# A change to a kernel

A Trainium2 kernel in Tile. Each change is traced through the code before it is run; then its result is given, and at the end why.

## The inputs

From the reference program:

~~~python
D_MODEL = 1024
BATCH = 1
SEQ = 256
DEPTH = 2
N_A_LAYERS = DEPTH // 2
N_B_LAYERS = DEPTH - N_A_LAYERS
LRU_WIDTH = 1280
LRU_BLOCK = 256
LRU_HEADS = LRU_WIDTH // LRU_BLOCK
CONV_WIDTH = 4
LRU_C = 8.0
N_HEADS = 8
N_KV_HEADS = 4
HEAD_DIM = 128
KV_GROUP = N_HEADS // N_KV_HEADS
MOBA_BLOCK = 256
MOBA_TOPK = 3
Q_CHUNK = 16
REL_BUCKETS = 32
REL_MAX_DIST = 128
D_FF = -(-8 * D_MODEL // (3 * 256)) * 256
RMS_EPS = 1e-6
NEG_INF = -1e30
N_META = 16
CHUNK = 128
PAD = CHUNK - N_META
EPS = 1e-6
CONV_A_WIDTH = D_MODEL
CONV_A_K = 3
SSD_HEAD_DIM = 64
SSD_HEADS = D_MODEL // SSD_HEAD_DIM
SSD_INNER = SSD_HEADS * SSD_HEAD_DIM
SSD_GROUPS = 4
SSD_STATE = 128
SSD_CONV_K = 4
SSD_CONV_DIM = SSD_INNER + 2 * SSD_GROUPS * SSD_STATE
RET_HEADS = 4
RET_QK_DIM = 256
RET_V_DIM = D_MODEL // RET_HEADS
RET_WIDTH = RET_HEADS * RET_V_DIM
ROPE_BASE = 10000.0
SB_HEADS = 8
SB_HEAD_DIM = D_MODEL // SB_HEADS
SB_WIDTH = SB_HEADS * SB_HEAD_DIM
N_BRANCH = 4
BRANCH_WIDTH = D_MODEL
def setup_inputs(seed=0):
    out = dict(first_inputs(seed))
    for name, value in second_inputs(seed + 1).items():
        if name != "x":
            out[name + "_2"] = value
    return out
def setup_inputs(seed=0):
    import zlib
    import numpy as np
    out = dict(_drawn_inputs(seed))
    spreads = {}
    factors = {'norm_mix': 4.208,
     'norm_ffn': 3.295,
     'lru_b_gates': 8.0,
     'kv_mod_b': 3.901,
     'kv_norm': 8.0,
     'ssd_conv_b_2': 2.855,
     'ssd_norm_2': 3.995,
     'norm_ffn_post_2': 3.164}
    for name, (base, spread) in spreads.items():
        noise = np.random.default_rng([zlib.crc32(name.encode()), seed]).standard_normal(out[name].shape)
        drawn = base * np.exp(spread * noise) if base else spread * noise
        out[name] = __import__('jax').numpy.asarray(drawn.astype(out[name].dtype))
    for name, factor in factors.items():
        out[name] = (out[name] * factor).astype(out[name].dtype)
    return out
~~~

## The kernel

This version passes the check below. Parts that the changes do not touch are left out, as marked.

~~~python
import math
from collections import deque
from contextlib import ExitStack
import numpy as np
import concourse.bass as bass
import concourse.tile as tile
from concourse import mybir
F32 = mybir.dt.float32
F32R = mybir.dt.float32r
AF = mybir.ActivationFunctionType
OP = mybir.AluOpType
AX = mybir.AxisListType
P = 128
D = 1024
KT = D // P
S = 256
NM = 16
T = S + NM
LW = 1280
LT = LW // P
DFF = 2816
FT = DFF // P
EPS = 1e-6
# ... lines 24 to 29 stand in the diff
O_Z, O_XBC, O_DT = 3072, 4096, 6144
O_RQ, O_RK, O_RV, O_RG = 6160, 7184, 8208, 9232
O_SQ, O_SK, O_SV, O_G = 10256, 11280, 12304, 13328
N_BLOCKS = 8 * 20 + 40 + 80 + 528 + 64 * 3 + 528 + 2 * (104 * 8 + 256 + 256 + 64 + 528)
COLS = {}
# ... lines 35 to 44 left out
        COLS[name] = (n, w)
        n += w
    return n
NCOL = _col_layout()
CONSTS = {}
# ... lines 50 to 62 left out
def _consts():
# ... lines 64 to 72 left out
    for s0, m, c0, n, t0 in SEG:
# ... lines 74 to 89 left out
    i = np.arange(512)
    dist = 255 - i
    oh = np.zeros((33, 512), np.float32)
    oh[_t5_bucket(dist)[:256], i[:256]] = 1.0
# ... lines 94 to 102 stand in the diff
        self.blocks = []
        self.nhalf = -(-N_BLOCKS // HB)
        self.raw, self.his, self.nconv = {}, {}, 0
        self.ndma = 0
# ... lines 107 to 118 stand in the diff
        nc = self.nc
        while self.nconv <= min(h, self.nhalf - 1):
            i = self.nconv
            self._dma_to(i)
# ... lines 123 to 130 stand in the diff
        i = len(self.blocks)
        h, o = divmod(i, HB)
        n = len(entries)
        assert o + n <= HB
# ... lines 135 to 139 left out
        hi, lo = self.his[h]
        return hi[:, o:o + n].rearrange("p a b -> p (a b)"), lo[:, o:o + n].rearrange("p a b -> p (a b)")
    def tick(self, n):
        b = self.cnt
# ... lines 144 to 150 stand in the diff
            self.gens.append(self.wait.popleft())
        for g in list(self.gens):
# ... lines 153 to 156 left out
    def start(self):
        while self.wait:
            self.step()
    def room(self, n):
        while len(self.gens) + len(self.wait) > n:
# ... lines 162 to 164 left out
    def mmps(self):
        return self.ps.tile([P, 512], F32, name="mm", tag="mm", bufs=5)
    def axps(self):
        return self.ps.tile([P, 512], F32, name="ax", tag="ax", bufs=3)
    def t272(self):
        return self.tp.tile([P, T], F32, name="t272", tag="t272", bufs=8)
    def col(self, name, i=0, n=1):
        o, w = COLS[name]
        return self.cols[:, o + i:o + i + n]
    def mm3(self, out, wh, wl, xh, xl, start, stop, **k):
        mm = self.nc.tensor.matmul
        mm(out, lhsT=wh, rhs=xh, start=start, stop=False, **k)
        mm(out, lhsT=wh, rhs=xl, start=False, stop=False, **k)
        mm(out, lhsT=wl, rhs=xh, start=False, stop=stop, **k)
    def split(self, hi, lo, src, scale=None):
        nc = self.nc
        if scale is None:
            nc.scalar.activation(hi, src, AF.Copy)
            nc.vector.tensor_sub(lo, src, hi.bitcast(F32))
        else:
            nc.scalar.activation(hi, src, AF.Copy, scale=scale)
            nc.vector.scalar_tensor_tensor(lo, src, scale, hi.bitcast(F32), op0=OP.mult, op1=OP.subtract)
    def pairA(self, n=T):
        t = self.pa.tile([P, 2, KT, T], F32R, name="pA", tag="A", bufs=self.na)
        return _Pair(lambda k, t=t: t[:, 0, k, :n], lambda k, t=t: t[:, 1, k, :n])
    def lin(self, X, nk, tiles, evac, group=1, c0=0, n=T):
# ... lines 191 to 204 stand in the diff
        pss = [self.mmps() for _ in tts]
        for k in range(KT):
            wh, wl = self.take([(name, ix, k * P, q0 + j * P) for j in range(4)])
            for ps, (t0, m) in zip(pss, tts):
                self._v3(ps[:m], X, k, t0, m, wh, wl)
            self.tick(4)
        for i, (ps, (t0, m)) in enumerate(zip(pss, tts)):
# ... lines 212 to 218 left out
    def ss_add(self, acc, src, first, n):
        nc = self.nc
        if first:
            nc.scalar.activation(acc[:, :n], src, AF.Square)
# ... lines 223 to 235 stand in the diff
    def softplus(self, out, x, n, rows=P):
        nc = self.nc
        e, d, q = (self.t272()[:rows, :n] for _ in range(3))
        nc.scalar.activation(e, x, AF.Abs)
        nc.scalar.activation(e, e, AF.Exp, scale=-1.0)
# ... lines 241 to 244 left out
        nc.vector.tensor_scalar(q, d, 2.0 / 17, 2.0 / 15, op0=OP.mult, op1=OP.add)
        for j in (13, 11, 9, 7, 5, 3, 1):
            nc.vector.tensor_mul(q, q, d)
            nc.vector.tensor_scalar(q, q, 2.0 / j, None, op0=OP.add)
# ... lines 249 to 256 stand in the diff
    def mod_tile(self):
# ... lines 258 to 268 stand in the diff
            self.mod_tile()
    def mod_vec(self, i, name, j):
        self.mod_upto(i + 8)
        t = self.p1.tile([P, 8], F32, name=f"mv{i}", bufs=1)
        self.nc.vector.tensor_add(t, self.mods[:, i:i + 8], self.col(name, j, 8))
        return t
    def mod_scale(self, i, name, j, norm):
# ... lines 276 to 284 stand in the diff
            nc.scalar.activation(X.hi(k), t[:, :S], AF.Identity, bias=shift[:, k:k + 1])
            nc.vector.scalar_tensor_tensor(X.lo(k), t[:, :S], shift[:, k:k + 1], X.hi(k).bitcast(F32),
                                           op0=OP.add, op1=OP.subtract)
    def ffn(self, X, gname, gix, uname, uix, uoff, dname, dix, evac, c0, n):
# ... lines 289 to 291 left out
        def part(k):
            if k < 16:
                B = A1 if k < 8 else A2
# ... lines 295 to 297 left out
        tiles = []
# ... lines 299 to 302 left out
        def ev(i, ps):
            j = i // 2
            if i % 2 == 0:
                t = self.t272()
                nc.scalar.activation(t[:, :n], ps, AF.Silu)
                keep[j] = t
            else:
                t = keep.pop(j)
                nc.vector.tensor_mul(t[:, :n], ps, t[:, :n])
                self.split(H.hi(j)[:, c0:c0 + n], H.lo(j)[:, c0:c0 + n], t[:, :n])
        self.lin(X, KT, tiles, ev, 4, c0, n)
        self.lin(H, FT, [(dname, dix, 0, j * P) for j in range(KT)], evac, 4, c0, n)
    def run(self, stop=None):
# ... lines 316 to 322 stand in the diff
            self.pa, self.pv = pool("a"), pool("v")
            self.dp = pool("d", space=bass.MemoryType.DRAM)
            self.na = 3
            self.x = self.cp.tile([P, KT, T], F32, name="x")
            nc.sync.dma_start(self.x[:, :, NM:], a["xT"])
            self.cols = self.cp.tile([P, NCOL], F32, name="cols")
# ... lines 329 to 336 stand in the diff
                return
# ... lines 338 to 355 stand in the diff
        cc = lambda n: K[:, CONSTS[n][0]:CONSTS[n][0] + CONSTS[n][1]]
        def keep(n, dt, name):
# ... lines 358 to 367 stand in the diff
        self.identr = keep("ident", F32R, "identr")
# ... lines 369 to 376 left out
        self.one = one
        self.oner = self.cp.tile([P, P], F32R, name="oner")
        nc.scalar.activation(self.oner, one, AF.Copy)
        self.nonr = self.cp.tile([P, P], F32R, name="nonr")
        nc.scalar.activation(self.nonr, one, AF.Copy, scale=-1.0)
        self.zr = self.cp.tile([P, P], F32R, name="zr")
# ... lines 383 to 405 stand in the diff
        x = self.x
        acc = self.cp.tile([P, T], F32, name="acc")
        self.acc = acc
# ... lines 409 to 423 stand in the diff
            return
# ... lines 425 to 427 left out
        r = self.rstd(acc, S)
# ... lines 429 to 441 stand in the diff
            nc.vector.scalar_tensor_tensor(x[:, k, NM:], x[:, k, NM:], self.col("fin", k), r[:, :S],
                                           op0=OP.mult, op1=OP.mult)
    def res_evac(self, g, n=S):
        nc, x, acc = self.nc, self.x, self.acc
        def ev(j, ps):
            nc.vector.scalar_tensor_tensor(x[:, j, NM:], ps, g[:, j:j + 1], x[:, j, NM:], op0=OP.mult, op1=OP.add)
# ... lines 448 to 458 stand in the diff
            if j == 0:
# ... lines 460 to 468 stand in the diff
        else:
            nc.scalar.activation(t, ps, AF.Identity, scale=taps[-1], bias=bias)
# ... lines 471 to 477 stand in the diff
        sp = pl.tile([P, LT], F32, name="sp")
# ... lines 479 to 485 stand in the diff
        tv = pl.tile([P, 12, S], F32, name="lruV")
        tm = pl.tile([P, 1, S], F32, name="lm")
        A = lambda j: ta[:, j]
        XI = lambda j: tv[:, j]
# ... lines 490 to 502 stand in the diff
            def ev(i, ps):
                j = 2 * h + i % 2
                t = self.t272()[:, :S]
# ... lines 506 to 524 stand in the diff
        Y1 = self.pairA(S)
        v = self.pv.tile([P, 2, 6, T], F32R, name="ly", tag="V", bufs=1)
# ... lines 527 to 550 stand in the diff
                 lambda j, ps: self.split(KP[:, 0, j], KP[:, 1, j], ps), 4, 0, S)
        self.vproj(Xk, [(0, P), (P, P)], "w_kv", (), 512,
                   lambda i, t0, m, ps: self.split(V[:, 0, i], V[:, 1, i], ps))
        sh = self.mod_vec(64, "mod_b1", 0)
        sc = self.mod_scale(72, "mod_b1", 8, "nmix1")
        X = self.pairA(S)
        self.modulated(X, r, sc, sh)
        O = self.pairA(S)
        scale = float(P ** -0.5)
        bias = {h: self.bias_read(pl, h) for h in range(2)}
# ... lines 561 to 596 left out
        def ev(h, ps):
            self.room(4)
            q = pl.tile([P, 2, S], F32R, name="q1", bufs=5)
            self.split(q[:, 0], q[:, 1], ps, scale)
            self.wait.append(head(h, q))
# ... lines 602 to 605 left out
    def part2(self, stop):
        nc, p2 = self.nc, self.p2
# ... lines 608 to 614 left out
        for q in (0, 32):
            nc.scalar.activation(self.G[q:q + 16], self.one[q:q + 16, 0:1].to_broadcast([16, T]), AF.Copy)
            nc.vector.memset(self.R[q + 64:q + 80], 1.0)
# ... lines 618 to 653 stand in the diff
        Yd = self.sb(X, l)
# ... lines 655 to 661 left out
        self.branch(X, Yc, l, 2, c0, n, False, None)
# ... lines 663 to 698 stand in the diff
        if hf == 0:
            return self.pv.tile([P, 2, 3, 512], F32R, name="vt", tag="V", bufs=1)
        return self.pa.tile([P, 2, 3, 512], F32R, name="va", tag="A", bufs=self.na)
    def qtile(self):
        return self.p2.tile([P, 2, T], F32R, name="qt", tag="q", bufs=4)
    def t432(self, tag, dt):
        return self.p2.tile([P, NSEG], dt, name="t432" + tag, tag="s" + tag, bufs=2)
    TT = ((0, 128), (128, 128), (256, 16))
    def seg3(self, ps, a, b):
        for s0, m, c0, n, t0 in SEG:
            self.mm3(ps[:m, c0:c0 + n], a[:, 0, s0:s0 + m], a[:, 1, s0:s0 + m], b[:, 0, t0:], b[:, 1, t0:],
                     False, False, skip_group_check=True)
    def pv3(self, out, m, vs, ph, pl):
        mm = self.nc.tensor.matmul
        for i, (s0, k, c0, n, t0) in enumerate(SEG):
            vh, vl = vs(i, k)
            h, lo = ph[:k, c0:c0 + n], pl[:k, c0:c0 + n]
            mm(out[:m, t0:T], lhsT=vh, rhs=h, start=i == 0, stop=False)
            mm(out[:m, t0:T], lhsT=vh, rhs=lo, start=False, stop=False)
# ... lines 718 to 723 stand in the diff
        def head(h, q, k, V, e0):
            ps = self.axps()
# ... lines 726 to 749 left out
            self.split(hi, lo, w)
            yield
            yield
# ... lines 753 to 767 stand in the diff
        nc, p2 = self.nc, self.p2
        mm = nc.tensor.matmul
        Y = _Pair(None, None)
        ps = self.mmps()
# ... lines 772 to 794 left out
        pf = p2.tile([P, KT, T], F32, name="pre", tag="pre", bufs=1)
        pre = lambda kt: pf[:, kt]
        ms = p2.tile([P, T], F32, name="ms", tag="ms", bufs=1)
        sqh = {}
        xd = self.pv.tile([P, 2, 2, 3, 256], F32R, name="xd", tag="V", bufs=1)
        scr = self.pa.tile([P, 2, 768 + NSEG], F32, name="scr", tag="A", bufs=self.na)
        def group(g, xs, zs, bq, cq):
# ... lines 802 to 841 left out
            for j in range(4):
# ... lines 843 to 855 left out
                self.split(hi, lo, t)
                if pend is not None:
                    tail(*pend)
                pend = (j, hi, lo)
# ... lines 860 to 868 stand in the diff
            self.start()
            bq, cq = self.qtile(), self.qtile()
# ... lines 871 to 889 stand in the diff
        s = self.t272()
        nc.scalar.activation(s, src, AF.Square)
# ... lines 892 to 902 stand in the diff
            yield
        yield
# ... lines 905 to 911 stand in the diff
        yield
        yield
        for g in range(4):
            pr = self.axps()
            for i in range(2):
                mm(pr[:, :T], lhsT=self.oner[32 * g:32 * g + 1], rhs=rr[32 * g:32 * g + 1, i], start=i == 0, stop=i == 1)
            for kt in (2 * g, 2 * g + 1):
                u = self.t272()
                if w is None:
                    nc.vector.tensor_mul(u, pre(kt), pr[:, :T])
                else:
                    nc.vector.scalar_tensor_tensor(u, pre(kt), self.col(w, kt), pr[:, :T], op0=OP.mult, op1=OP.mult)
                self.split(Y.hi(kt), Y.lo(kt), u)
                yield
    def ret(self, X, l):
        nc, p2 = self.nc, self.p2
        mm = nc.tensor.matmul
        Y = _Pair(None, None)
        pf = p2.tile([P, KT, T], F32, name="pre", tag="pre", bufs=1)
        pre = lambda kt: pf[:, kt]
        ms = p2.tile([P, T], F32, name="ms", tag="ms", bufs=1)
        sqh = {}
# ... lines 934 to 957 left out
        for hf in range(2):
# ... lines 959 to 969 left out
            for h in range(2 * hf, 2 * hf + 2):
                qs, ks = [], []
                gs = p2.tile([P, 2, T], F32, name="zs", tag="zs", bufs=2)
# ... lines 973 to 979 stand in the diff
                    nc.vector.tensor_mul(b, ps, self.sin)
                    hold[i % 2] = (a, b)
                    if i % 2:
                        self.start()
# ... lines 984 to 998 stand in the diff
        Y = self.pairA()
        hold = {}
        def ev(i, ps):
            j = i // 3
            if i % 3 == 0:
                hold["c"] = self.t272()
                nc.scalar.activation(hold["c"], ps, AF.Copy)
# ... lines 1006 to 1012 stand in the diff
                self.split(Y.hi(j), Y.lo(j), v)
        tiles = []
        for j in range(KT):
            for o in (O_AC, O_AX, O_AB):
                tiles.append(("w_in_2", (l,), 0, o + j * P))
# ... lines 1018 to 1021 left out
def _layout(inp, blocks):
# ... lines 1023 to 1044 left out
    put("lcw", _tiles(inp["lru_conv_w"][0]))
    put("lcb", _tiles(inp["lru_conv_b"][0]))
    put("lbg", _tiles(inp["lru_b_gates"][0]))
    put("lam", _tiles(inp["lru_lambda"][0]))
# ... lines 1049 to 1061 stand in the diff
    wdt = np.stack([w[:, O_DT:O_DT + 16].reshape(KT, P, 16).transpose(1, 0, 2) for w in inp["w_in_2"]], axis=1)
    return {
        "xT": fm(inp["x"][0]), "metaT": fm(inp["meta_2"]), "c": np.ascontiguousarray(inp["c"]),
        "cols": c, "consts": _consts(), "wall": wall, "mods": mods, "relT": relT,
        "wdt": np.ascontiguousarray(wdt),
# ... lines 1067 to 1080 stand in the diff
    return nc, k.blocks
def kernel(**inputs):
# ... lines 1083 to 1088 left out
~~~

## The check

Each version is built for the chip and then run in the instruction-level simulator with its race detector on. The run must end, and the outputs must be finite and agree with the reference within bounds. A version can fail by a data race, a semaphore race, a deadlock, NaN or inf, wrong values, a read of memory that it has not written, or a refusal by the build. The simulator fills memory that was never written with NaN and refuses most reads of bytes that still belong to an earlier tile. Tile gives a tile its slot at its first write; tiles of one tag take their slots in the order in which the code first writes them, while other ready work may be reordered; a deadlock over slots is found when the kernel is built.

## Change 1, to the kernel above

~~~diff
--- before.py
+++ after.py
@@ -24,6 +24,9 @@
 NEG = -1e30
 HB = 8
 RAWB = 5
+TLS = True
+HP = 1000
+HPD = 1000
 SEG = ((0, 128, 0, 272, 0), (128, 128, 272, 144, 128), (256, 16, 416, 16, 256))
 NSEG = 432
 O_AB, O_AC, O_AX = 0, 1024, 2048
@@ -94,9 +97,10 @@
     oh[32, 256:] = NEG
     put("oh", oh)
     return c
+MOD_ORDER = [i // 2 + 8 * (i % 2) for i in range(16)] + list(range(16, 112))
 class _Pair:
     def __init__(self, hi, lo):
-        self.hi, self.lo = hi, lo
+        self.hi, self.lo, self.early = hi, lo, None
 class _Kernel:
     def __init__(self, tc, a):
         self.tc, self.nc, self.a = tc, tc.nc, a
@@ -107,12 +111,13 @@
         self.gens, self.wait = [], deque()
         self.cnt = 0
         self.modn = 0
-        self.mod_on = False
+        self.mod_rate = self.mod_acc = 0.0
     def _dma_to(self, c):
         while self.ndma <= min(c, self.nhalf - 1):
             i = self.ndma
             r = self.wp.tile([P, HB, P], F32, name="wraw", tag="wr", bufs=RAWB)
-            self.nc.sync.dma_start(r, self.a["wall"][i])
+            with self.tc.high_priority(HPD if i > 8 else 0):
+                self.nc.sync.dma_start(r, self.a["wall"][i])
             self.raw[i] = r
             self.ndma += 1
     def _conv_to(self, h):
@@ -123,8 +128,9 @@
             r = self.raw.pop(i)
             hi = self.wp.tile([P, HB, P], F32R, name="whi", tag="wh", bufs=4)
             lo = self.wp.tile([P, HB, P], F32R, name="wlo", tag="wl", bufs=4)
-            nc.scalar.activation(hi, r, AF.Copy)
-            nc.vector.tensor_sub(lo, r, hi.bitcast(F32))
+            with self.tc.high_priority(HP):
+                nc.scalar.activation(hi, r, AF.Copy)
+                nc.vector.tensor_sub(lo, r, hi.bitcast(F32))
             self.his[i] = (hi, lo)
             self.nconv += 1
     def take(self, entries):
@@ -144,7 +150,9 @@
         self.cnt += n
         for _ in range(self.cnt // 4 - b // 4):
             self.step()
-        if self.mod_on and self.cnt // 8 != b // 8:
+        self.mod_acc += n / 8 * self.mod_rate
+        while self.mod_acc >= 1 and self.modn < 112:
+            self.mod_acc -= 1
             self.mod_tile()
     def step(self):
         while self.wait and len(self.gens) < 2:
@@ -191,14 +199,18 @@
         i = 0
         while i < len(tiles):
             g = tiles[i:i + group]
-            pss = [self.mmps() for _ in g]
+            pss = [self.mmps() if j < 5 else self.axps() for j in range(len(g))]
+            Z, wrap, m = X, None, n
+            if X.early:
+                Z, wrap, m = X.early
+                X.early = None
             for k in range(nk):
                 for ps, (name, ix, r0, q0) in zip(pss, g):
                     wh, wl = self.take([(name, ix, r0 + k * P, q0)])
-                    self.mm3(ps[:, :n], wh, wl, X.hi(k)[:, c0:c0 + n], X.lo(k)[:, c0:c0 + n], k == 0, k == nk - 1)
+                    self.mm3(ps[:, :m], wh, wl, Z.hi(k)[:, c0:c0 + m], Z.lo(k)[:, c0:c0 + m], k == 0, k == nk - 1)
                     self.tick(1)
             for j, ps in enumerate(pss):
-                evac(i + j, ps[:, :n])
+                evac(i + j, wrap(ps) if wrap else ps[:, :n])
             i += group
             group = 1
     def vproj(self, X, tts, name, ix, q0, evac):
@@ -223,13 +235,13 @@
         else:
             s = self.t272()
             nc.scalar.activation(s[:, :n], src, AF.Square)
-            nc.gpsimd.tensor_add(acc[:, :n], acc[:, :n], s[:, :n])
-    def rstd(self, acc, n):
+            nc.vector.tensor_add(acc[:, :n], acc[:, :n], s[:, :n])
+    def rstd(self, acc, n, eps=None):
         nc = self.nc
         ps = self.axps()
         nc.tensor.matmul(ps[:, :n], lhsT=self.onesD, rhs=acc[:, :n], start=True, stop=True)
         t = self.t272()
-        nc.scalar.activation(t[:, :n], ps[:, :n], AF.Sqrt, bias=self.eps)
+        nc.scalar.activation(t[:, :n], ps[:, :n], AF.Sqrt, bias=eps or self.eps)
         r = self.tp.tile([P, T], F32, name="rst", tag="rst", bufs=1)
         nc.vector.reciprocal(r[:, :n], t[:, :n])
         return r
@@ -249,8 +261,8 @@
         nc.vector.tensor_mul(q, q, e)
         nc.vector.scalar_tensor_tensor(out, x, 0.0, q, op0=OP.max, op1=OP.add)
     def mod_dma(self, c):
-        while self.mod_nd <= min(c, 55):
-            t = self.mp.tile([P, 2, D], F32, name="mraw", bufs=2)
+        while self.mod_nd <= min(c, 111):
+            t = self.mp.tile([P, D], F32, name="mraw", bufs=4)
             self.nc.sync.dma_start(t, self.a["mods"][self.mod_nd])
             self.mod_raw[self.mod_nd] = t
             self.mod_nd += 1
@@ -258,11 +270,11 @@
         i = self.modn
         if i >= 112:
             return
-        self.mod_dma(i // 2 + 1)
-        scr = self.mp.tile([P, D], F32, name="mscr", bufs=1)
-        self.nc.vector.scalar_tensor_tensor(
-            scr, self.mod_raw[i // 2][:, i % 2], 1.0, self.cbc, op0=OP.mult, op1=OP.mult,
-            accum_out=self.mods[:, i:i + 1])
+        self.mod_dma(i + 3)
+        w, o = self.mod_raw.pop(i), MOD_ORDER[i]
+        o = self.mods[:, o:o + 1]
+        scr = self.mp.tile([P, D], mybir.dt.bfloat16, name="mdump", bufs=1)
+        self.nc.vector.scalar_tensor_tensor(scr, w, 1.0, self.cbc, op0=OP.mult, op1=OP.mult, accum_out=o)
         self.modn += 1
     def mod_upto(self, n):
         while self.modn < n:
@@ -276,9 +288,27 @@
         t = self.mod_vec(i, name, j)
         self.nc.vector.scalar_tensor_tensor(t, t, 1.0, self.col(norm, 0, 8), op0=OP.add, op1=OP.mult)
         return t
-    def modulated(self, X, r, scale, shift):
-        nc = self.nc
+    def early1(self, X, scale, shift):
+        nc = self.nc
+        t = self.pa.tile([P, 2, KT, T], F32R, name="pA", tag="A", bufs=self.na)
         for k in range(KT):
+            xk, sc = self.x[:, k, NM:], scale[:, k:k + 1]
+            nc.scalar.activation(t[:, 0, k, :S], xk, AF.Copy, scale=sc)
+            nc.vector.scalar_tensor_tensor(t[:, 1, k, :S], xk, sc, t[:, 0, k, :S].bitcast(F32),
+                                           op0=OP.mult, op1=OP.subtract)
+        self.split(t[:, 0, :, S], t[:, 1, :, S], shift)
+        def wrap(ps):
+            c = self.tp.tile([P, 1], F32, name="cshift", bufs=4)
+            nc.scalar.activation(c, ps[:, S:S + 1], AF.Copy)
+            u = self.t272()[:, :S]
+            nc.vector.tensor_mul(u, ps[:, :S], X.r[:, :S])
+            nc.vector.tensor_scalar(u, u, c, None, op0=OP.add)
+            return u
+        X.early = (_Pair(lambda k: t[:, 0, k], lambda k: t[:, 1, k]), wrap, S + 1)
+    def modulated(self, X, r, scale, shift, ks=range(KT)):
+        nc = self.nc
+        X.r = r
+        for k in ks:
             t = self.t272()
             nc.vector.scalar_tensor_tensor(t[:, :S], self.x[:, k, NM:], scale[:, k:k + 1], r[:, :S],
                                            op0=OP.mult, op1=OP.mult)
@@ -316,7 +346,6 @@
         nc, tc, a = self.nc, self.tc, self.a
         es = self.es = ExitStack()
         with es:
-            es.enter_context(tc.manual_schedule())
             pool = lambda name, **k: es.enter_context(tc.tile_pool(name=name, bufs=1, **k))
             self.cp, self.wp, self.tp = pool("c"), pool("w"), pool("t")
             self.ps = pool("ps", space=bass.MemoryType.PSUM)
@@ -329,8 +358,7 @@
             with ExitStack() as e1:
                 self.p1 = e1.enter_context(tc.tile_pool(name="p1", bufs=1))
                 self.mp = e1.enter_context(tc.tile_pool(name="mp", bufs=1))
-                with tc.tile_pool(name="su", bufs=1) as su:
-                    self.setup(su)
+                self.setup()
                 self.part1(stop)
             if stop in ("l0mix", "l0", "l1mix", "l1"):
                 nc.sync.dma_start(a["out"], self.x[:, :, NM:])
@@ -338,18 +366,25 @@
             with ExitStack() as e2:
                 self.p2 = e2.enter_context(tc.tile_pool(name="p2", bufs=1))
                 self.part2(stop)
-            nc.sync.dma_start(a["out"], self.x[:, :, NM:])
-    def setup(self, su):
+            if stop:
+                nc.sync.dma_start(a["out"], self.x[:, :, NM:])
+    def setup(self):
         nc, a = self.nc, self.a
         self.mod_nd, self.mod_raw = 0, {}
         self.cbc = self.p1.tile([P, D], F32, name="cbc")
         c = a["c"]
         nc.sync.dma_start(self.cbc, bass.AP(tensor=c.tensor, offset=c.offset, ap=[[0, P], [1, D]]))
         self.mods = self.p1.tile([P, 112], F32, name="mods")
-        self.mod_dma(0)
+        self.mod_dma(1)
         nc.sync.dma_start(self.cols, a["cols"])
         nc.scalar.activation(self.cbc, self.cbc, AF.Silu)
-        self.mod_dma(1)
+        self.mod_dma(3)
+        self.eps = self.cp.tile([P, 1], F32, name="eps")
+        nc.vector.memset(self.eps, EPS)
+        self.onesD = self.cp.tile([P, P], F32, name="onesD")
+        nc.vector.memset(self.onesD, 1.0 / D)
+    def setup2(self, su):
+        nc, a = self.nc, self.a
         K = su.tile([P, NCONST], F32, name="K")
         nc.sync.dma_start(K, a["consts"])
         nc.sync.dma_start(self.x[:, :, :NM], a["metaT"])
@@ -358,10 +393,8 @@
             t = self.cp.tile([P, CONSTS[n][1]], dt, name=name)
             nc.scalar.activation(t, cc(n), AF.Copy)
             return t
-        self.eps = self.cp.tile([P, 1], F32, name="eps")
-        nc.vector.memset(self.eps, EPS)
-        self.onesD = self.cp.tile([P, P], F32, name="onesD")
-        nc.vector.memset(self.onesD, 1.0 / D)
+        self.eps4 = self.cp.tile([P, 1], F32, name="eps4")
+        nc.vector.memset(self.eps4, 4 * EPS)
         one = self.cp.tile([P, P], F32, name="one")
         nc.vector.memset(one, 1.0)
         self.ident = keep("ident", F32, "ident")
@@ -383,23 +416,18 @@
         nc.scalar.activation(self.zr, one, AF.Copy, scale=0.0)
         relT = su.tile([33, 8], F32, name="relT")
         nc.sync.dma_start(relT, a["relT"])
-        L = 512
-        dr = self.dp.tile([8, P, L], F32, name="bias")
-        oh = cc("oh")
-        for h in range(8):
-            ps = self.axps()
-            nc.tensor.matmul(ps, lhsT=relT[:, h:h + 1].to_broadcast([33, P]), rhs=oh[:33], start=True, stop=True)
-            t = su.tile([P, L], F32, name="brow", bufs=2)
-            nc.scalar.activation(t, ps, AF.Copy)
-            nc.sync.dma_start(dr[h], t)
-        self.bias_dr = dr
+        self.bias_dr = self.dp.tile([8, 512], F32, name="bias")
+        ps = self.axps()
+        nc.tensor.matmul(ps[:8], lhsT=relT, rhs=cc("oh")[:33], start=True, stop=True)
+        t = su.tile([8, 512], F32, name="brow")
+        nc.scalar.activation(t, ps[:8], AF.Copy)
+        nc.sync.dma_start(self.bias_dr, t)
     def bias_read(self, pool, h):
         full = self.bias_dr[:]
-        L = 512
         b = pool.tile([P, 384], F32, name="bias", bufs=3)
         for c0, n, o in ((0, 128, 255), (128, 256, 127)):
-            src = bass.AP(tensor=full.tensor, offset=full.offset + h * P * L + o, ap=[[L - 1, P], [1, n]])
-            self.nc.sync.dma_start(b[:, c0:c0 + n], src)
+            src = bass.AP(tensor=full.tensor, offset=full.offset + h * 512 + o, ap=[[512, 1], [-1, P], [1, n]])
+            self.nc.sync.dma_start(b[:, c0:c0 + n].rearrange("(a p) n -> a p n", a=1), src)
         return b
     def part1(self, stop):
         nc, tc, a = self.nc, self.tc, self.a
@@ -409,15 +437,20 @@
         for k in range(KT):
             self.ss_add(acc, x[:, k, NM:], k == 0, S)
         r = self.rstd(acc, S)
-        self.mod_upto(16)
-        self.mod_dma(9)
-        self._dma_to(RAWB - 1)
-        self._conv_to(1)
-        shift = self.mod_vec(0, "mod_b0", 0)
-        scale = self.mod_scale(8, "mod_b0", 8, "nmix0")
         X = self.pairA(S)
-        self.modulated(X, r, scale, shift)
-        self.mod_on = True
+        bn = self.p1.tile([P, 8], F32, name="bn")
+        nc.vector.scalar_tensor_tensor(bn, self.col("mod_b0", 8, 8), 1.0, self.col("nmix0", 0, 8), op0=OP.add, op1=OP.mult)
+        sc = self.p1.tile([P, 8], F32, name="sc0")
+        sh = self.p1.tile([P, 8], F32, name="sh0")
+        for k in range(KT):
+            self.mod_upto(2 * k + 2)
+            nc.vector.tensor_scalar(sh[:, k:k + 1], self.mods[:, k:k + 1], self.col("mod_b0", k), None, op0=OP.add)
+            nc.vector.tensor_scalar(sc[:, k:k + 1], self.mods[:, 8 + k:9 + k], self.col("nmix0", k), bn[:, k:k + 1],
+                                    op0=OP.mult, op1=OP.add)
+            self.modulated(X, r, sc, sh, [k])
+            self._conv_to(k if k < 3 else 2)
+            self._dma_to(min(k, RAWB - 1))
+        self.mod_rate = 0.7
         with ExitStack() as e:
             self.lru(X, e)
         if stop == "l0mix":
@@ -429,13 +462,14 @@
         kvsh = self.mod_vec(48, "kvmod_b", 0)
         kvsc = self.mod_scale(56, "kvmod_b", 8, "kvn")
         Xk = self.pairA(S)
+        self.early1(Xk, kvsc, kvsh)
         self.modulated(Xk, r, kvsc, kvsh)
+        with self.tc.tile_pool(name="su", bufs=1) as su:
+            self.setup2(su)
         with ExitStack() as e:
             self.moba(Xk, r, e)
         if stop == "l1mix":
             return
-        self.mod_upto(112)
-        self.mod_on = False
         self.ffn1(1)
         r = self.rstd(acc, S)
         for k in range(KT):
@@ -448,11 +482,13 @@
             self.ss_add(acc, x[:, j, NM:], j == 0, S)
         return ev
     def ffn1(self, l):
+        self.mod_rate = 0.62
         base = 64 * l
         r = self.rstd(self.acc, S)
         sh = self.mod_vec(base + 24, f"mod_b{l}", 24)
         sc = self.mod_scale(base + 32, f"mod_b{l}", 32, f"nffn{l}")
         X = self.pairA(S)
+        self.early1(X, sc, sh)
         self.modulated(X, r, sc, sh)
         st = {}
         def ev(j, ps):
@@ -460,9 +496,8 @@
                 st["e"] = self.res_evac(self.mod_vec(base + 40, f"mod_b{l}", 40))
             st["e"](j, ps)
         self.ffn(X, "ffn_w_gate", (l,), "ffn_w_up", (l,), 0, "ffn_w_down", (l,), ev, 0, S)
-    def conv(self, ps, taps, bias, n):
-        nc = self.nc
-        t = self.t272()[:, :n]
+    def conv(self, t, ps, taps, bias, n):
+        nc = self.nc
         nt = len(taps)
         if bias is None:
             nc.scalar.activation(t, ps, AF.Copy, scale=taps[-1])
@@ -471,7 +506,6 @@
         for i in range(1, nt):
             nc.vector.scalar_tensor_tensor(t[:, i:], ps[:, :n - i], taps[nt - 1 - i], t[:, i:],
                                            op0=OP.mult, op1=OP.add)
-        return t
     def lru(self, X, e):
         nc = self.nc
         pl = e.enter_context(self.tc.tile_pool(name="lru", bufs=1))
@@ -479,7 +513,7 @@
         lamn = pl.tile([P, LT], F32, name="lamn")
         nc.vector.tensor_scalar(lamn, self.col("lam", 0, LT), -1.0, None, op0=OP.mult)
         self.softplus(sp, lamn, LT)
-        nc.vector.tensor_scalar(sp, sp, 2.0, None, op0=OP.mult)
+        nc.vector.tensor_scalar(sp, sp, -4.0, None, op0=OP.mult)
         hb = pl.tile([P, 2 * LT], F32, name="hb")
         nc.vector.tensor_scalar(hb, self.col("lbg", 0, 2 * LT), 0.5, None, op0=OP.mult)
         ta = self.pa.tile([P, 17, S], F32, name="lruA", tag="A", bufs=self.na)
@@ -490,13 +524,13 @@
         M = lambda j: ta[:, 10 + j] if j < 7 else tv[:, 3 + j] if j < 9 else tm[:, 0]
         xcs = {}
         def ev_x(j, ps):
-            t = self.conv(ps, [self.col("lcw", 10 * i + j) for i in range(4)], self.col("lcb", j), S)
             if j % 2 == 0:
-                xcs[j // 2] = (pl.tile([P, 2, 2, S], F32R, name="xc", bufs=2), pl.tile([P, 2, S], F32, name="xf", bufs=2))
+                xcs[j // 2] = (pl.tile([P, 2, 2, S], F32R, name="xc", bufs=3), pl.tile([P, 2, S], F32, name="xf", bufs=3))
             q, f = xcs[j // 2]
+            t = f[:, j % 2]
+            self.conv(t, ps, [self.col("lcw", 10 * i + j) for i in range(4)], self.col("lcb", j), S)
             nc.scalar.activation(q[:, j % 2, 0], t, AF.Copy)
             nc.vector.tensor_sub(q[:, j % 2, 1], t, q[:, j % 2, 0].bitcast(F32))
-            nc.gpsimd.tensor_copy(f[:, j % 2], t)
         def gates(h):
             q, f = xcs[h]
             XC = _Pair(lambda k: q[:, k, 0], lambda k: q[:, k, 1])
@@ -506,19 +540,21 @@
                 if i < 2:
                     nc.scalar.activation(t, ps, AF.Tanh, scale=0.5, bias=hb[:, j:j + 1])
                     nc.vector.tensor_scalar(t, t, 1.0, sp[:, j:j + 1], op0=OP.add, op1=OP.mult)
-                    nc.scalar.activation(M(j), t, AF.Tanh)
-                    nc.vector.tensor_scalar(t, M(j), 1.0, None, op0=OP.add)
-                    nc.vector.reciprocal(A(j), t)
+                    nc.scalar.activation(A(j), t, AF.Exp)
+                    nc.scalar.activation(t, t, AF.Tanh, scale=-1.0)
+                    u = self.t272()[:, :S]
+                    nc.scalar.activation(u, A(j), AF.Square)
+                    nc.vector.scalar_tensor_tensor(M(j), u, 1.0, t, op0=OP.add, op1=OP.mult)
                 else:
                     nc.scalar.activation(t, ps, AF.Tanh, scale=0.5, bias=hb[:, LT + j:LT + j + 1])
                     nc.vector.scalar_tensor_tensor(XI(j), t, 1.0, f[:, i % 2],
                                                    op0=OP.add, op1=OP.mult)
             self.lin(XC, 2, [("lru_w_gates", (0, h), 0, i * P) for i in range(4)], ev, 1, 0, S)
         xt = lambda h: [("lru_w_in", (0,), 0, LW + (2 * h + i) * P) for i in range(2)]
-        self.lin(X, KT, xt(0) + xt(1), ev_x, 4, 0, S)
+        self.lin(X, KT, xt(0) + xt(1) + xt(2), ev_x, 6, 0, S)
         for h in range(5):
-            if 0 < h < 4:
-                self.lin(X, KT, xt(h + 1), lambda j, ps, h=h: ev_x(2 * h + 2 + j, ps), 1, 0, S)
+            if 0 < h < 3:
+                self.lin(X, KT, xt(h + 2), lambda j, ps, h=h: ev_x(2 * h + 4 + j, ps), 1, 0, S)
             gates(h)
         for m in (ta[:, 10:17], tv[:, 10:12], tm[:, 0]):
             nc.scalar.activation(m, m, AF.Sqrt)
@@ -527,24 +563,20 @@
         Y = _Pair(lambda k: Y1.hi(k) if k < 8 else v[:, 0, k - 8, :S],
                   lambda k: Y1.lo(k) if k < 8 else v[:, 1, k - 8, :S])
         def ev_y(j, ps):
-            nc.vector.tensor_mul(M(j), M(j), XI(j))
-            nc.vector.tensor_mul(M(j), M(j), A(j))
-            nc.vector.tensor_scalar(A(j), A(j), 2.0, -1.0, op0=OP.mult, op1=OP.add)
+            nc.vector.scalar_tensor_tensor(M(j), M(j), 0.5, XI(j), op0=OP.mult, op1=OP.mult)
             nc.vector.tensor_tensor_scan(XI(j), A(j), M(j), 0.0, op0=OP.mult, op1=OP.add)
             s = self.t272()[:, :S]
-            nc.scalar.activation(s, ps, AF.Square)
-            nc.vector.tensor_scalar(s, s, 0.044715, 1.0, op0=OP.mult, op1=OP.add)
-            nc.vector.tensor_mul(s, ps, s)
-            nc.scalar.activation(s, s, AF.Tanh, scale=math.sqrt(2.0 / math.pi))
-            nc.vector.scalar_tensor_tensor(s, s, 1.0, ps, op0=OP.add, op1=OP.mult)
-            nc.vector.scalar_tensor_tensor(s, s, 0.5, XI(j), op0=OP.mult, op1=OP.mult)
+            nc.scalar.activation(s, ps, AF.Gelu_apprx_tanh)
+            nc.vector.tensor_mul(s, s, XI(j))
             self.split(Y.hi(j), Y.lo(j), s)
+        self.mod_rate = 0.7
         self.lin(X, KT, [("lru_w_in", (0,), 0, j * P) for j in range(LT)], ev_y, 1, 0, S)
         g = self.mod_vec(16, "mod_b0", 16)
         self.lin(Y, LT, [("lru_w_out", (0,), 0, j * P) for j in range(KT)], self.res_evac(g), 4, 0, S)
     def moba(self, Xk, r, e):
         nc = self.nc
         pl = e.enter_context(self.tc.tile_pool(name="moba", bufs=1))
+        self.mod_rate = 1.0
         KP = pl.tile([P, 2, 4, S], F32R, name="kp")
         V = self.pv.tile([P, 2, 2, 512], F32R, name="vp", tag="V", bufs=1)
         self.lin(Xk, KT, [("w_kv", (), 0, j * P) for j in range(4)],
@@ -618,36 +650,56 @@
         wdt = self.t272()[:, :256].rearrange("p (l k h) -> p l k h", l=2, k=KT)
         nc.sync.dma_start(wdt, self.a["wdt"])
         self.wdtl = p2.tile([P, 2, KT, 16], F32R, name="wdtl")
+        o, n = COLS["scw0"][0], 160
+        self.chalf = p2.tile([P, n], F32, name="chalf")
+        nc.vector.tensor_scalar(self.chalf, self.cols[:, o:o + n], 0.5, None, op0=OP.mult)
         self.wdth = p2.tile([P, 2, KT, 16], F32R, name="wdth")
         nc.scalar.activation(self.wdth, wdt, AF.Copy)
         nc.vector.tensor_sub(self.wdtl, wdt, self.wdth.bitcast(F32))
-        acc = self.acc
-        for k in range(KT):
-            self.ss_add(acc, x[:, k], k == 0, T)
         for l in range(2):
             self.layer(l, stop)
             if stop == f"p2_{l}":
                 return
+    def early2(self, X, w, c0, n):
+        nc = self.nc
+        U = self.pairA()
+        for k in range(KT):
+            xk, wk = self.x[:, k, c0:c0 + n], self.col(w, k)
+            hi = U.hi(k)[:, c0:c0 + n]
+            nc.scalar.activation(hi, xk, AF.Copy, scale=wk)
+            nc.vector.scalar_tensor_tensor(U.lo(k)[:, c0:c0 + n], xk, wk, hi.bitcast(F32), op0=OP.mult, op1=OP.subtract)
+        def wrap(ps):
+            u = self.t272()[:, :n]
+            nc.vector.tensor_mul(u, ps[:, :n], X.r[:, :n])
+            return u
+        X.early = (U, wrap, n)
     def normed(self, X, r, w, c0, n):
         nc = self.nc
+        X.r = r
         for k in range(KT):
             t = self.t272()
             nc.vector.scalar_tensor_tensor(t[:, :n], self.x[:, k, c0:c0 + n], self.col(w, k), r[:, :n],
                                            op0=OP.mult, op1=OP.mult)
             self.split(X.hi(k)[:, c0:c0 + n], X.lo(k)[:, c0:c0 + n], t[:, :n])
-    def post(self, B, r, w, c0, n, acc):
+    def post(self, B, r, c0, n, acc):
         nc, x = self.nc, self.x
+        for k in range(0, KT, 2):
+            b, xk = B[:, k:k + 2, :n], x[:, k:k + 2, c0:c0 + n]
+            nc.vector.tensor_mul(b, b, r[:, None, :n].to_broadcast([P, 2, n]))
+            nc.vector.tensor_add(xk, xk, b)
+            if acc is None:
+                nc.sync.dma_start(self.a["out"][:, k:k + 2], xk)
+    def prenorm(self, w, c0, n):
+        acc = self.acc
+        X = self.pairA()
+        self.early2(X, w, c0, n)
         for k in range(KT):
-            t = self.t272()
-            nc.vector.scalar_tensor_tensor(t[:, :n], B[:, k, :n], self.col(w, k), r[:, :n], op0=OP.mult, op1=OP.mult)
-            nc.gpsimd.tensor_add(x[:, k, c0:c0 + n], x[:, k, c0:c0 + n], t[:, :n])
-            if acc is not None:
-                self.ss_add(acc, x[:, k, c0:c0 + n], k == 0, n)
+            self.ss_add(acc, self.x[:, k, c0:c0 + n], k == 0, n)
+        self.normed(X, self.rstd(acc, n), w, c0, n)
+        return X
     def layer(self, l, stop):
         nc, p2 = self.nc, self.p2
-        X = self.pairA()
-        r = self.rstd(self.acc, T)
-        self.normed(X, r, f"mpre{l}", 0, T)
+        X = self.prenorm(f"mpre{l}", 0, T)
         c0 = 0 if l == 0 else NM
         n = T - c0
         self.merged = p2.tile([P, KT, T], F32, name="merged", tag="B", bufs=1)
@@ -663,36 +715,41 @@
         MG = self.pairA()
         self.branch(X, Ya, l, 0, c0, n, False, MG)
         acc = self.acc
+        def evac(B, w):
+            def ev(j, ps):
+                nc.scalar.activation(B[:, j, :n], ps, AF.Copy, scale=self.col(w, j))
+                self.ss_add(acc, ps, j == 0, n)
+            return ev
         B = self.pa.tile([P, 2 * KT, T], F32, name="mix", tag="A", bufs=self.na)
+        self.preload(AF.Sqrt)
+        self.lin(MG, KT, [("w_out_2", (l,), 0, j * P) for j in range(KT)], evac(B, f"mpost{l}"), 4, c0, n)
+        self.post(B, self.rstd(acc, n, self.eps4), c0, n, acc)
+        X = self.prenorm(f"fpre{l}", c0, n)
+        h = {}
         def ev(j, ps):
-            nc.scalar.activation(B[:, j, :n], ps, AF.Copy)
-            self.ss_add(acc, ps, j == 0, n)
-        self.lin(MG, KT, [("w_out_2", (l,), 0, j * P) for j in range(KT)], ev, 4, c0, n)
-        r = self.rstd(acc, n)
-        self.post(B, r, f"mpost{l}", c0, n, acc)
-        r = self.rstd(acc, n)
-        X = self.pairA()
-        self.normed(X, r, f"fpre{l}", c0, n)
-        B = self.pa.tile([P, 2 * KT, T], F32, name="mix", tag="A", bufs=self.na)
+            if j == 0:
+                self.preload(AF.Sqrt)
+                h["B"] = self.pa.tile([P, 2 * KT, T], F32, name="mix", tag="A", bufs=self.na)
+            evac(h["B"], f"fpost{l}")(j, ps)
         self.ffn(X, "w_ffn_in_2", (l,), "w_ffn_in_2", (l,), DFF, "w_ffn_out_2", (l,), ev, c0, n)
-        r = self.rstd(acc, n)
-        self.post(B, r, f"fpost{l}", c0, n, acc if l == 0 else None)
+        self.post(h["B"], self.rstd(acc, n), c0, n, acc if l == 0 else None)
+    def preload(self, f):
+        d = self.tp.tile([P, 1], F32, name="dummy", bufs=1)
+        self.nc.scalar.activation(d, self.eps, f)
     def branch(self, X, Y, l, b, c0, n, first, MG):
         nc, M = self.nc, self.merged
         for j in range(KT):
             g = self.t272()
             self.lin(X, KT, [("w_in_2", (l,), 0, O_G + b * D + j * P)],
-                     lambda i, ps: nc.scalar.activation(g[:, :n], ps, AF.Sigmoid), 1, c0, n)
+                     lambda i, ps: nc.scalar.activation(g[:, :n], ps, AF.Tanh, scale=0.5), 1, c0, n)
             def ev(i, ps):
                 m = M[:, j, c0:c0 + n]
+                d = m if first else g[:, :n]
+                nc.vector.scalar_tensor_tensor(d, g[:, :n], 1.0, ps, op0=OP.add, op1=OP.mult)
                 if first:
-                    nc.vector.tensor_mul(m, ps, g[:, :n])
                     return
-                nc.vector.tensor_mul(g[:, :n], ps, g[:, :n])
-                if MG is None:
-                    nc.gpsimd.tensor_add(m, m, g[:, :n])
-                else:
-                    nc.vector.tensor_add(m, m, g[:, :n])
+                nc.vector.tensor_add(m, m, d)
+                if MG is not None:
                     self.split(MG.hi(j)[:, c0:c0 + n], MG.lo(j)[:, c0:c0 + n], m)
             self.lin(Y, KT, [("w_branch_2", (l, b), 0, j * P)], ev, 1, c0, n)
     def vtile(self, hf):
@@ -718,6 +775,7 @@
             mm(out[:m, t0:T], lhsT=vl, rhs=h, start=False, stop=i == 2)
     def sb(self, X, l):
         nc = self.nc
+        self.tc.keep_in_program_order(nc.scalar.preload_act_table_set("natural_log_exp_and_others"))
         Y = self.pairA()
         mm = nc.tensor.matmul
         scale = float(P ** -0.5)
@@ -753,15 +811,25 @@
             po = self.axps()
             self.pv3(po, P, lambda i, kk: (V[:kk, 0, i, e0:e0 + P], V[:kk, 1, i, e0:e0 + P]), hi, lo)
             self.split(Y.hi(h), Y.lo(h), po[:, :T])
+        def qk(hs):
+            t = []
+            for _ in hs:
+                self.start()
+                t.append((self.qtile(), self.qtile()))
+            tiles = [("w_in_2", (l,), 0, o + h * P) for h in hs for o in (O_SQ, O_SK)]
+            def ev(i, ps):
+                q = t[i // 2][i % 2]
+                self.split(q[:, 0], q[:, 1], ps, None if i % 2 else scale)
+            self.lin(X, KT, tiles, ev, len(tiles))
+            return t
         for hf in range(2):
+            if hf == 0:
+                first = qk((0, 1))
             V = self.vtile(hf)
             self.vproj(X, self.TT, "w_in_2", (l,), O_SV + hf * 512,
                        lambda i, t0, m, ps: self.split(V[:m, 0, i], V[:m, 1, i], ps))
             for h in range(4 * hf, 4 * hf + 4):
-                self.start()
-                q, k = self.qtile(), self.qtile()
-                self.lin(X, KT, [("w_in_2", (l,), 0, O_SQ + h * P), ("w_in_2", (l,), 0, O_SK + h * P)],
-                         lambda i, ps: self.split((q, k)[i][:, 0], (q, k)[i][:, 1], ps, None if i else scale))
+                q, k = first[h] if h < 2 else qk((h,))[0]
                 self.wait.append(head(h, q, k, V, (h % 4) * P))
         return Y
     def ssd(self, X, l):
@@ -860,9 +928,9 @@
                 yield
             yield
             tail(*pend)
-        def conv_silu(ci, ps):
-            t = self.conv(ps, [self.col(f"scw{l}", 16 * i + ci) for i in range(4)], self.col(f"scb{l}", ci), T)
-            return t
+        ch = self.chalf
+        o = COLS["scw0"][0]
+        cw, cb0 = COLS[f"scw{l}"][0] - o, COLS[f"scb{l}"][0] - o
         for g in range(4):
             xs = p2.tile([P, 2, T], F32, name="xs", bufs=2)
             zs = p2.tile([P, 2, T], F32, name="zs", tag="zs", bufs=2)
@@ -871,19 +939,21 @@
             tiles = [8 + g, 12 + g, 2 * g, 2 * g + 1]
             def ev(i, ps):
                 if i >= 4:
-                    nc.scalar.activation(zs[:, i - 4], ps, AF.Silu)
+                    self.silu2(zs[:, i - 4], ps)
                     return
-                t = conv_silu(tiles[i], ps)
-                if i >= 2:
-                    nc.scalar.activation(xs[:, i - 2], t, AF.Silu)
-                else:
-                    nc.scalar.activation(t, t, AF.Silu)
+                t, u, ci = self.t272(), self.t272(), tiles[i]
+                self.conv(t, ps, [ch[:, cw + 16 * k + ci:cw + 16 * k + ci + 1] for k in range(4)],
+                          ch[:, cb0 + ci:cb0 + ci + 1], T)
+                nc.scalar.activation(u, t, AF.Tanh)
+                d = xs[:, i - 2] if i >= 2 else t
+                nc.vector.scalar_tensor_tensor(d, u, 1.0, t, op0=OP.add, op1=OP.mult)
+                if i < 2:
                     q = (bq, cq)[i]
                     self.split(q[:, 0], q[:, 1], t)
             self.lin(X, KT, [("w_in_2", (l,), 0, O_XBC + c * P) for c in tiles]
                      + [("w_in_2", (l,), 0, O_Z + (2 * g + i) * P) for i in range(2)], ev)
             self.wait.append(group(g, xs, zs, bq, cq))
-        self.wait.append(self.gnorm(pre, ms, f"snw{l}", Y))
+        self.wait.append(self.gnorm(pre, ms, f"snw{l}", Y, 1.0))
         return Y
     def sq_part(self, sqh, g, i, src, ms):
         nc = self.nc
@@ -892,11 +962,14 @@
         if i == 0:
             sqh[g] = s
             return
-        nc.gpsimd.tensor_add(s, sqh.pop(g), s)
+        nc.vector.tensor_add(s, sqh.pop(g), s)
         ps = self.axps()
         nc.tensor.matmul(ps[:, :T], lhsT=self.z[:, 96 - 32 * g:224 - 32 * g], rhs=s, start=True, stop=True)
         nc.scalar.activation(ms[32 * g:32 * g + 32], ps[32 * g:32 * g + 32, :T], AF.Copy)
-    def gnorm(self, pre, ms, w, Y):
+    def silu2(self, out, ps):
+        self.nc.scalar.activation(out, ps, AF.Tanh, scale=0.5)
+        self.nc.vector.scalar_tensor_tensor(out, out, 1.0, ps, op0=OP.add, op1=OP.mult)
+    def gnorm(self, pre, ms, w, Y, scale):
         nc, p2 = self.nc, self.p2
         mm = nc.tensor.matmul
         while len(self.gens) > 1:
@@ -905,7 +978,7 @@
         A = self.pairA()
         Y.hi, Y.lo = A.hi, A.lo
         t = self.t272()
-        nc.scalar.activation(t, ms, AF.Sqrt, bias=self.eps)
+        nc.scalar.activation(t, ms, AF.Sqrt, bias=self.eps4, scale=scale)
         nc.vector.reciprocal(t, t)
         rr = self.qtile()
         self.split(rr[:, 0], rr[:, 1], t)
@@ -973,7 +1046,7 @@
                 hold = {}
                 def ev(i, ps):
                     if i >= 4:
-                        nc.scalar.activation(gs[:, i - 4], ps, AF.Silu)
+                        self.silu2(gs[:, i - 4], ps)
                         return
                     a, b = self.t272(), self.t272()
                     nc.vector.tensor_mul(a, ps, self.cos)
@@ -984,15 +1057,15 @@
                         dst = (qs, ks)[i // 2]
                         dst += [self.qtile(), self.qtile()]
                         (c1, s1), (c2, s2) = hold[0], hold[1]
-                        nc.gpsimd.tensor_sub(c1, c1, s2)
-                        nc.gpsimd.tensor_add(s1, s1, c2)
+                        nc.vector.tensor_sub(c1, c1, s2)
+                        nc.vector.tensor_add(s1, s1, c2)
                         self.split(dst[0][:, 0], dst[0][:, 1], c1)
                         self.split(dst[1][:, 0], dst[1][:, 1], s1)
                 tl = [O_RQ + h * 256, O_RQ + h * 256 + P, O_RK + h * 256, O_RK + h * 256 + P,
                       O_RG + h * 256, O_RG + h * 256 + P]
                 self.lin(X, KT, [("w_in_2", (l,), 0, o) for o in tl], ev)
                 self.wait.append(head(h, qs, ks, gs, V, (h % 2) * 256))
-        self.wait.append(self.gnorm(pre, ms, None, Y))
+        self.wait.append(self.gnorm(pre, ms, None, Y, 4.0))
         return Y
     def convmix(self, X, l):
         nc = self.nc
@@ -1006,7 +1079,8 @@
             elif i % 3 == 1:
                 u = hold["c"]
                 nc.vector.tensor_mul(u, ps, u)
-                hold["v"] = self.conv(u, [self.col(f"ca{l}", 8 * i + j) for i in range(3)], None, T)
+                hold["v"] = self.t272()
+                self.conv(hold["v"], u, [self.col(f"ca{l}", 8 * i + j) for i in range(3)], None, T)
             else:
                 v = hold["v"]
                 nc.vector.tensor_mul(v, ps, v)
@@ -1049,13 +1123,11 @@
     wall = np.empty((N_BLOCKS // HB, P, HB, P), np.float32)
     for i, (name, ix, r0, q0) in enumerate(blocks):
         wall[i // HB, :, i % HB] = inp[name][ix][r0:r0 + P, q0:q0 + P]
-    mods = np.empty((56, P, 2, D), np.float32)
-    rows = [inp["mod_w"][0], inp["kv_mod_w"], inp["mod_w"][1]]
-    i = 0
-    for w in rows:
-        for q in range(0, w.shape[1], P):
-            mods[i // 2, :, i % 2] = w[:, q:q + P].T
-            i += 1
+    mods = np.empty((112, P, D), np.float32)
+    cols = [(w, q) for w in (inp["mod_w"][0], inp["kv_mod_w"], inp["mod_w"][1]) for q in range(0, w.shape[1], P)]
+    for i, o in enumerate(MOD_ORDER):
+        w, q = cols[o]
+        mods[i] = w[:, q:q + P].T
     relT = np.ones((33, 8), np.float32)
     relT[:32] = inp["rel_bias"].T
     fm = lambda v: np.ascontiguousarray(v.T.reshape(KT, P, -1).transpose(1, 0, 2))
@@ -1067,14 +1139,14 @@
     }
 SHAPES = {
     "xT": (P, KT, S), "metaT": (P, KT, NM), "c": (1, D), "cols": (P, NCOL), "consts": (P, NCONST),
-    "wall": (N_BLOCKS // HB, P, HB, P), "mods": (56, P, 2, D), "relT": (33, 8), "wdt": (P, 2, KT, 16),
+    "wall": (N_BLOCKS // HB, P, HB, P), "mods": (112, P, D), "relT": (33, 8), "wdt": (P, 2, KT, 16),
 }
 def _build(stop=None):
     import concourse.bacc as _bacc
     nc = _bacc.Bacc("TRN2", target_bir_lowering=False, num_devices=1)
     a = {n: nc.dram_tensor(f"in_{n}_dram", s, F32, kind="ExternalInput").ap() for n, s in SHAPES.items()}
     a["out"] = nc.dram_tensor("out_0_dram", (P, KT, S), F32, kind="ExternalOutput").ap()
-    with tile.TileContext(nc) as tc:
+    with tile.TileContext(nc, schedule_with_timeline_sim=TLS) as tc:
         k = _Kernel(tc, a)
         k.run(stop)
     assert stop or len(k.blocks) == N_BLOCKS, len(k.blocks)
~~~

### Trace

1. The diff, hunk by hunk.
 - Constants `TLS`, `HP`, `HPD`, `MOD_ORDER`; `_Pair.early`.
 - `_dma_to` and `_conv_to` gain priorities (tags wr, wh, wl). `manual_schedule` goes, and the timeline scheduler comes in.
 - `tick` uses `mod_rate` and `mod_acc`.
 - `lin` takes PSUM from ax past five tiles and may use an early operand.
 - `ss_add` moves to Vector; `rstd` takes an eps.
 - `mod_dma` and `mod_tile`: 112 tiles of [P,1024], four slots, a bf16 dump.
 - `early1`, `early2` and `prenorm` add tiles of tag A.
 - `setup` is divided, and `setup2` runs after the first `ffn1`. The bias table becomes [8,512], read with a step of -1.
 - `part1` interleaves modulation with its vectors.
 - `lru`: new algebra, xc and xf with three buffers, a group of six.
 - `part2`: `chalf`, `post` in place, output DMAs inside `post`.
 - `branch`, `silu2` and `gnorm` use doubled values. `sb` makes two q/k pairs first. `_layout` has new mods.

2. Mod tiles. `mod_tile` i calls `mod_dma(i + 3)`. Trip 0: tiles 0 to 3 are loaded, 4 of 4 slots. Trip 1 loads tile 4 into tile 0's slot, whose read in trip 0 is already traced. Trip 111 loads nothing new. Column order is 0, 8, 1, 9, ..., 7, 15, then 16 upward. At k=0 `mod_upto(2)` gives columns 0 and 8; at k=7 `mod_upto(16)` gives 7 and 15. `mods[i]` on the host uses the same `cols[o]`. For later vectors `mod_upto(i + 8)` covers consecutive columns.

3. Can `mod_tile` run after the pool mp closes, since `mod_rate` is never reset? `mod_vec(base + 40)` with base 64 calls `mod_upto(112)` inside part 1, and `tick` asks for `self.modn < 112`. Closed. The dump is bf16 but `accum_out` is an F32 column of `mods`; VectorE computes in FP32, so no narrow accumulator is named.

4. First scale. Old: (m + b + 1)*g. New: `bn` = (b+1)*g and `sc` = m*g + bn. Equal. Both pointer scalars are F32, so they have the same dtype, as the Trainium skill's VectorE page requires of two in one instruction.

5. `lin` with early. For `early1`, Z is x*scale in columns 0..255 and shift in column 256. All 257 columns are written for each k, by the per-k lines and `self.split(t[:, 0, :, S], ...)`. The output is 257 fp32 columns, inside one 512-column bank. `wrap` gives r*W'(scale*x) + W'shift, the modulated product. `X.r` is set in `modulated`, called before `lin`. `X.early = None` confines it to the first group, and `wrap` is reset per group. Is an odd F32R moving width of 257 legal? The Trainium skill does not say. This stays a risk.

6. `early2`: U holds x*w over c0..c0+n, and the matmul reads exactly that. In layer 1's FFN c0=16, m=256: columns 16..271, all written. `sb` with `n=T` reads an X from `prenorm(..., 0, T)`, and its first `lin` is `qk((0, 1))`, before `vproj`. Good.

7. Tag A, three slots.
 - `ffn1`: early t, X, then A1 at the first evacuation. A2 follows at j=8, when t is long read. The mix tile of part 2 waits for X, whose last read precedes the down projection.
 - kv: t, Xk, then moba's X; O follows after t or Xk.
 - `sb`: U, X, Y or va; the fourth tile takes U's slot, whose last reader is the first group.
 - Layer: MG and mix, then U and X; MG is done once `w_out_2` ends.
 No wait leads to a later reader.

8. rst has one slot. `post` reads its r before `prenorm` calls `rstd` again. In moba one r serves Xk's wrap and X, with no `rstd` between. Closed.

9. The group of six: five mm plus one of three ax. No generators wait in `lru`. Evacuation makes xcs 0, 1, 2 in three slots. h=0 runs gates(0); h=1 makes xcs[3] (j = 6, 7) in slot 0; h=2 makes xcs[4] (j = 8, 9) after gates(1). Heads 3 and 4 find theirs made. `self.conv` writes directly to `f[:, j % 2]`, shape [P,256].

10. LRU algebra. sp is -4 softplus and t is 2σ·sp = -8σ·softplus. A = exp(t); tanh(-t)(1+A²) = 1-A². The square root follows, and 0.5·XI restores σ·x. The old form, (1-tanh)/(1+tanh) with 4σ·softplus, gives the same A. tanh of a nonnegative number keeps the square root's input nonnegative. The Gelu approximation equals the removed polynomial form, and the ScalarE page names a `gelu_apprx_tanh` set.

11. Factors of two. `branch` yields 2σ·y, so merged is doubled; `rstd` with `eps4` gives 1/(2·rms). `silu2` is 2·silu. In ssd scale 1.0 with 4·EPS suits a doubled `pre`; in ret 4.0 suits squares taken before the gate. The lines that call `sq_part` are left out, but the two scales match a norm after gating and before gating. The conv form halves t, and (tanh t + 1)·t is silu of 2t, exact.

12. `chalf` holds 160 columns from scw0. Four taps of 16 plus a bias of 16 make 80 per layer, 160 in all if the columns are contiguous. The layout is left out, so contiguity is unshown.

13. Bias table. Element (p, c) is row[o - p + c]: for o=255, 128..382; for o=127, n=256, 0..382. In range, and equal to the old step of 511 over repeated rows. The destination is `rearrange("(a p) n -> a p n", a=1)`, with partitions in dim 1 after a dim of size 1. The DMA page warns that a non-leading dim stepping partitions mis-addresses. Does the size-1 dim survive to the instruction? The DMA page's engine-count rule skips size-1 dims, but that does not settle addressing. The second risk stays open.

14. Moved setup. `eps` and `onesD` remain in `setup`, before the first `rstd`. Meta columns of x, ident, one and `eps4` are written in `setup2`; the printed part-1 code before it reads only `x[:, k, NM:]`. `softplus` has hidden lines, but its printed ones need none of these. relT [33,8] by oh[33,512] writes `ps[:8]`, and exactly those rows are copied.

15. `sb`: `qk((0, 1))` takes all four q slots. Heads 0 and 1 are appended after `vproj`. At h=2 `self.start()` starts the waiting heads; up to two enter `gens` and advance, so their score reads should be traced before q2 is written. Head lines 726 to 749 are left out, yet the old loop relied on the same first stage. Space: xc grows 4 KiB and xf 2 KiB while mdump saves 2 KiB; the total cannot be formed.

16. `post`: b is scaled by r over [P,2,n], then added to x. Layer 1 sends `x[:, k:k+2, 16:272]` to `out[:, k:k+2]`, all eight k in four DMAs. Removing the manual schedule leaves the tile dependencies, which order every printed access.

17. Weighing: no certain fault emerges. The riskiest new accesses are the bias read's size-1 leading dim and the 257-column F32R matmul; the first addresses the right elements when read flat, the second stays within written bytes (`self.split(t[:, 0, :, S], ...)`) and one bank. A build refusal would be the next most likely outcome. The forecast is a pass.

Verdict before the run: it passes the check (chance of passing: 66 in 100).

### Result

The version was refused by the build.

~~~text
ValueError: I-4624: neuron-cc cannot compile the DMA traced at kernel.py:430. Its source access pattern on bias_4310 is [[-1, 128], [1, 1], [1, 128]] ([step, count] in elements, after Bass reshaped it to match the other side), starting at element 255. Dim 0 has a step of -1, and only a later dim may step backwards through DRAM. Issue one DMA for each step of dim 0, or copy in forward order and reorder afterwards (a matmul with a flipped identity reverses the partitions of finite values).
  line 1158, in kernel: r = _run(nc, [{f"in_{n}_dram": v for n, v in arrays.items()}], core_ids=[0])
~~~

## Trying a fix

The message names the source of the first read in `bias_read`: start element 255 is h=0 with o=255, count 128 is n. The change wrote the source as `[[512, 1], [-1, P], [1, n]]` and gave the destination a leading dim of 1. Step 13 asked whether that dim survives. Bass reshaped the pair to [[-1, 128], [1, 1], [1, 128]], so the partition dim leads and steps backwards through DRAM, which is refused. The second read, with o=127, has the same fault. A repair needs element row[o - p + c] from a positive partition step. With 128 copies of a row, 512 apart, a step of 511 gives that. The copies can come from one DMA that repeats the [8, 512] SBUF tile as its source, so the single small matmul stays.

~~~diff
--- before.py
+++ after.py
@@ -417,16 +417,16 @@
         relT = su.tile([33, 8], F32, name="relT")
         nc.sync.dma_start(relT, a["relT"])
-        self.bias_dr = self.dp.tile([8, 512], F32, name="bias")
+        self.bias_dr = self.dp.tile([8, P, 512], F32, name="bias")
         ps = self.axps()
         nc.tensor.matmul(ps[:8], lhsT=relT, rhs=cc("oh")[:33], start=True, stop=True)
         t = su.tile([8, 512], F32, name="brow")
         nc.scalar.activation(t, ps[:8], AF.Copy)
-        nc.sync.dma_start(self.bias_dr, t)
+        nc.sync.dma_start(self.bias_dr, t[:, None, :].to_broadcast([8, P, 512]))
     def bias_read(self, pool, h):
         full = self.bias_dr[:]
         b = pool.tile([P, 384], F32, name="bias", bufs=3)
         for c0, n, o in ((0, 128, 255), (128, 256, 127)):
-            src = bass.AP(tensor=full.tensor, offset=full.offset + h * 512 + o, ap=[[512, 1], [-1, P], [1, n]])
-            self.nc.sync.dma_start(b[:, c0:c0 + n].rearrange("(a p) n -> a p n", a=1), src)
+            src = bass.AP(tensor=full.tensor, offset=full.offset + h * P * 512 + o, ap=[[511, P], [1, n]])
+            self.nc.sync.dma_start(b[:, c0:c0 + n], src)
         return b
     def part1(self, stop):
~~~

Partition p reads element o + 511p + c, which is column o - p + c of copy p: 128 to 382 for o=255 and 0 to 382 for o=127. Every such element is written, and no dim steps backwards. SBUF use is unchanged; the DRAM table grows to 2 MiB. The new risk is the write's zero-step middle dim on the SBUF source, though a source may repeat. A hidden refusal of the 257-column matmul or a fault in scheduling could still show. Chance of passing: 68 in 100.

The patched version was refused by the build.

~~~text
DOES NOT COMPILE: (Matmult: I-1861)Source Kernel "_build:"File "kernel.py",line 184 [INTERNAL_ERROR] [NCC_IXCG864] ISA check failed
 6# 0x000055FE0F23159B in bin/walrus_driver
[cut]
~~~

### A second try, on top of the first

The refusal of the bias read no longer shows; step 5's open risk shows now. The message, whose trace is cut, says that I-1861, a matmul traced at line 184, fails the ISA check. It names no width. The printed code puts the three matmuls of `mm3` about there. `early1` hands over `S + 1` = 257, and `lin` then makes F32R matmuls with `ps[:, :257]` and 257 moving columns. `mm3` calls from the printed `lin` otherwise run over S=256 or T=272 columns, both even, so the odd count is the likely fault. A repair needs an even count while column 256 still carries the shift product. Column 257 fits in T=272 and in the bank. It must be written, so it gets the shift too. Mending `early1` covers `ffn1` and the kv projection.

~~~diff
--- before.py
+++ after.py
@@ -297,5 +297,6 @@
             nc.vector.scalar_tensor_tensor(t[:, 1, k, :S], xk, sc, t[:, 0, k, :S].bitcast(F32),
                                            op0=OP.mult, op1=OP.subtract)
-        self.split(t[:, 0, :, S], t[:, 1, :, S], shift)
+        for s in (S, S + 1):
+            self.split(t[:, 0, :, s], t[:, 1, :, s], shift)
         def wrap(ps):
             c = self.tp.tile([P, 1], F32, name="cshift", bufs=4)
@@ -305,5 +306,5 @@
             nc.vector.tensor_scalar(u, u, c, None, op0=OP.add)
             return u
-        X.early = (_Pair(lambda k: t[:, 0, k], lambda k: t[:, 1, k]), wrap, S + 1)
+        X.early = (_Pair(lambda k: t[:, 0, k], lambda k: t[:, 1, k]), wrap, S + 2)
     def modulated(self, X, r, scale, shift, ks=range(KT)):
         nc = self.nc
~~~

Each early matmul of `early1` now covers 258 columns, an even count, all written in both halves and inside one 512-column bank. `wrap` still reads columns 0 to 256, so values stay the same and column 257 is ignored. No tile grows. If the check objected to something other than the odd count, the refusal returns. Values, races and the zero-step bias write have yet to be tested in a run, which holds the estimate down. Chance of passing: 77 in 100.

The patched version passed the check.

The run confirms that the build takes both the 258-column operand and the repeated bias table, and that values and races pass; the patched version was not run on a chip. The patch cures both faults. It gives up the one stored row per head, since `bias_dr` again holds P copies, and it multiplies one unused column. The two bias edits were never run apart. The first try said that a repair needs a positive partition step; the message also offers one DMA for each step of dim 0, or a forward copy reordered afterwards, so this is one repair of several. The printed code shows no other place to mend.

## Why change 1 failed

For the bias read, the deciding rule comes from the message alone: only a later dim may step backwards through DRAM. Before the change, P stored copies of each row let the read use a step of `L - 1`, which is positive, so no dim went backwards.

The first refusal hid a second fault. `early1` passed an odd count of F32R moving columns. The second message states no rule on width. The runs bear one out for these matmuls: 257 columns were refused, and 258, the only thing changed besides writing the extra column, passed. Before the change the `lin` calls moved `S` or `T` columns, both even.

On a chip. The build refuses this version, so no program exists and nothing reaches a chip.

The trace in hindsight. Step 13 stood at the right lines but tested the wrong side. It asked of the destination whether "the size-1 dim survive[s] to the instruction", and of the source only whether its elements were in range and equal to the old ones. The backward step was never questioned as a legal DRAM source pattern, though the added size-1 dims move no data.

Step 5 asked the right question, whether "an odd F32R moving width of 257" is legal, and left it open.

Step 17 named both accesses as the riskiest, then let "addresses the right elements when read flat" and "stays within written bytes" stand for legality. It forecast a pass with two build risks open, and the build refused both accesses, the bias read for its source and not for the destination that step 13 doubted.

To carry over. When a change makes a DMA walk DRAM backwards, check which dim carries the negative step after the pattern has been reshaped to match the other side, and do not count a leading dim of size 1 as keeping that step out of dim 0. When a change adds a column to an F32R matmul, keep the moving width even, and write the padding column.
